# A change to a kernel

A Trainium2 kernel in Tile for eight cores. Each change is traced through the code before it is run; then its result is given, and at the end why.

## The inputs

From the reference program:

~~~python
D_MODEL = 1024
BATCH = 1
SEQ = 128
DEPTH = 1
DEC_BATCH = 1
DEC_SEQ = 512
PAST_LEN = 128
GRID_W = 64
D_MIX = D_MODEL
C_CONV = D_MIX // 2
CONV_K = 31
N_HEADS = 4
D_NOPE = 128
D_ROPE = 64
D_V = 128
D_ATT = N_HEADS * D_V
Q_LORA = 384
KV_LORA = 256
IN_COLS = 2 * C_CONV + Q_LORA + KV_LORA + D_ROPE
SPLITS = (2 * C_CONV, 2 * C_CONV + Q_LORA, 2 * C_CONV + Q_LORA + KV_LORA)
N_GROUPS = 4
E_PER_GROUP = 8
N_EXPERTS = N_GROUPS * E_PER_GROUP
TOP_K = 2
D_EXPERT = 256
ROPE_BASE = 10000.0
EPS = 1e-6
Q_BLOCK = 128
ATT_SCALE = (D_NOPE + D_ROPE) ** -0.5
kernel_name = "hymba_conformer_mla_hiermoe_diffusion_step"
_drawn_inputs = setup_float32
def setup_float32(seed: int = 0) -> dict:
    key = jax.random.key(0)
    ks = jax.random.split(key, 32)
    f = jnp.float32
    L, D = DEPTH, D_MODEL
    def nrm(k, shape, scale):
        return jax.random.normal(k, shape, f) * scale
    return {
        "x_prompt": nrm(ks[0], (BATCH, SEQ, D), 1.0),
        "x_sample": nrm(ks[1], (DEC_BATCH, DEC_SEQ, D), 1.0),
        "cache_ckv": nrm(ks[2], (DEC_BATCH, L, PAST_LEN, KV_LORA), 1.0),
        "cache_krope": nrm(ks[3], (DEC_BATCH, L, PAST_LEN, D_ROPE), 1.0),
        "c": nrm(ks[4], (DEC_BATCH, D), 1.0),
        "c_ctx": nrm(ks[5], (D,), 1.0),
        "w_ada": nrm(ks[6], (L, D, 6 * D), 0.5 * D ** -0.5),
        "b_ada": nrm(ks[7], (L, 6 * D), 0.02),
        "g_pre1": 1.0 + nrm(ks[8], (L, D), 0.05),
        "g_post1": 1.0 + nrm(ks[9], (L, D), 0.05),
        "g_pre2": 1.0 + nrm(ks[10], (L, D), 0.05),
        "g_post2": 1.0 + nrm(ks[11], (L, D), 0.05),
        "w_in": nrm(ks[12], (L, D, IN_COLS), D ** -0.5),
        "w_dw": nrm(ks[13], (L, CONV_K, C_CONV), CONV_K ** -0.5),
        "b_dw": nrm(ks[14], (L, C_CONV), 0.02),
        "conv_ln_g": 1.0 + nrm(ks[15], (L, C_CONV), 0.05),
        "conv_ln_b": nrm(ks[16], (L, C_CONV), 0.02),
        "q_norm_g": 1.0 + nrm(ks[17], (L, Q_LORA), 0.05),
        "kv_norm_g": 1.0 + nrm(ks[18], (L, KV_LORA), 0.05),
        "w_uq": nrm(ks[19], (L, Q_LORA, N_HEADS * (D_NOPE + D_ROPE)), Q_LORA ** -0.5),
        "w_ukv": nrm(ks[20], (L, KV_LORA, N_HEADS * (D_NOPE + D_V)), KV_LORA ** -0.5),
        "w_out": nrm(ks[21], (L, D_MIX, D), D_MIX ** -0.5),
        "w_rg": nrm(ks[22], (L, D, N_GROUPS), D ** -0.5),
        "b_rg": nrm(ks[23], (L, N_GROUPS), 0.01),
        "w_re": nrm(ks[24], (L, D, N_EXPERTS), D ** -0.5),
        "b_re": nrm(ks[25], (L, N_EXPERTS), 0.01),
        "w_gate": nrm(ks[26], (L, N_EXPERTS, D, D_EXPERT), D ** -0.5),
        "w_up": nrm(ks[27], (L, N_EXPERTS, D, D_EXPERT), D ** -0.5),
        "w_down": nrm(ks[28], (L, N_EXPERTS, D_EXPERT, D), D_EXPERT ** -0.5),
    }
def setup_float32(seed=0):
    import zlib
    import numpy as np
    out = dict(_drawn_inputs(seed))
    spreads = {}
    factors = {'g_post2': 3.971, 'q_norm_g': 4.838, 'b_re': 3.15}
    for name, (base, spread) in spreads.items():
        noise = np.random.default_rng([zlib.crc32(name.encode()), seed]).standard_normal(out[name].shape)
        drawn = base * np.exp(spread * noise) if base else spread * noise
        out[name] = jnp.asarray(drawn.astype(out[name].dtype))
    for name, factor in factors.items():
        out[name] = (out[name] * factor).astype(out[name].dtype)
    return out
def setup_inputs():
    return {k: jnp.asarray(v).astype(jnp.bfloat16) for k, v in setup_float32(0).items()}
~~~

## The kernel

This version passes the check below. Parts that the changes do not touch are left out, as marked.

~~~python
import ml_dtypes
import numpy as np
import concourse.bass as bass
import concourse.tile as tile
from concourse import mybir
from concourse.libnrt import PhysicalAddress
from concourse.replica_groups import get_dma_mask_from_physical, logical_to_physical_core_id
bf = mybir.dt.bfloat16
f16 = mybir.dt.float16
f32 = mybir.dt.float32
f32r = mybir.dt.float32r
u32 = mybir.dt.uint32
AF = mybir.ActivationFunctionType
OP = mybir.AluOpType
AX = mybir.AxisListType
RG = [list(range(8))]
EPS = 1e-6
SCALE = 192.0 ** -0.5
CAP = 16
def input_shard_spec():
    ax = ("core_a", "core_b", "hbm")
    return {
        "w_ada": (None, ax, None),
        "c": (None, ax),
        "c_ctx": (ax,),
    }
def _const_table():
    t = np.zeros((128, 260), np.float32)
    t[:, 0:128] = np.eye(128)
    t[:80, 128:208] = np.triu(np.ones((80, 80)), 1)
    t[:, 208:224] = np.where(np.arange(16) < CAP, np.arange(16) - 1000, 5000)
    t[:, 224:256] = np.arange(32)
    t[:, 256:260] = np.arange(4)
    return t
PT_W = 140 + 94 + 46
def _core_table():
# ... lines 37 to 40 left out
    for r in range(8):
# ... lines 42 to 46 left out
        for base, pos in ((0, row), (32, col)):
            ang = freqs[:, None] * pos[None, :]
            cos[base : base + 16] = np.cos(ang)
            cos[base + 16 : base + 32] = np.cos(ang)
# ... lines 51 to 74 left out
def kernel(tc, ins, outs):
    nc = tc.nc
    V, A, G, T, SY = nc.vector, nc.scalar, nc.gpsimd, nc.tensor, nc.sync
# ... lines 78 to 89 left out
    ):
        place = {}
        def region(pool, items):
            for nm, o_ in items:
                place[nm] = (pool, o_)
        region(ov1, [("w_inA", 0), ("w_inB", 11264), ("w_adaB", 27648), ("w_adaA", 35840), ("dg", 39936), ("w_g", 0), ("w_u", 16384), ("disp", 39936), ("recv", 48128)]
               + [("sh2r", 64512)] + [(f"ybuf{e}", 56320 + 2048 * e) for e in range(4)] + [(f"yrec{e}", 64512 + 2048 * e) for e in range(4)])
        region(ov2, [("w_out", 0), ("fall", 0), ("qgB", 0), ("ckr_", 768), ("qg_", 1792), ("junk2", 4096)])
# ... lines 98 to 101 left out
        def S(shape, dt, name):
            if name in place:
                pool, o_ = place[name]
                return pool.tile(shape, dt, name=name, offset=o_)
            return sb.tile(shape, dt, name=name)
        def PS(shape, dt=f32, tag="a"):
            return pp.tile(shape, dt, name="ps", tag=tag)
        sync_dep = mybir.DependencyInfo(mybir.DependencyClass.Sync, mybir.DependencyReason.DATA)
        bulk = []
        def load(eng, out, in_, pace=0):
            i = eng.dma_start(out=out, in_=in_)
            if pace:
                if len(bulk) >= pace:
                    tc.add_manual_dep(i.ins, bulk[-pace].name, sync_dep, reason="pace")
                bulk.append(i.ins)
            return i
        with tc.manual_schedule():
# ... lines 119 to 125 left out
            def vload(eng, nm):
                o, n = off[nm]
                eng.dma_start(out=vrow[o : o + n, :], in_=ins[nm][0, :].rearrange("(n p) -> n p", p=128))
# ... lines 129 to 144 left out
            qgB = S([128, 384], bf, "qgB")
            bdr = S([1, 512], bf, "bdr")
            w_out = S([128, 8, 1024], bf, "w_out")
            wrb = S([128, 8, 36], bf, "wrb")
# ... lines 149 to 162 left out
            def window(p, own, lim):
                e0 = (8 - p) // 8
                e7 = (p + 1) // 8
                return nc.s_assert_within(p * own + (e0 * 15 - e7 * 15 - 15), 0, lim)
# ... lines 167 to 170 left out
            SY.dma_start(out=ptab[:], in_=ptab_d[bass.ds(pis, 1), :, :].rearrange("o p f -> p (o f)"))
            idf = ctab[:, 0:128]
            iq16, iota32, iota4 = ctab[0:80, 208:224], ctab[0:80, 224:256], ctab[0:80, 256:260]
            cosT, sinT, cosR, sinR = (rtab[:, 64 * i : 64 * i + 64] for i in range(4))
            hmask = ptab[:, 0:140]
            permS, permP = ptab[0:94, 140:234], ptab[0:46, 234:280]
            zt = S([128, 512], bf, "zt")
            V.memset(zt[:], 0.0)
            def warm(tile_, n):
                for _ in range(n):
                    T.matmul(tile_[:, 0:512], zt[:, 0:128], zt[:], start=True, stop=True, skip_group_check=True)
            def ps2():
                return pp.tile([128, 1024], f32, name="ps2", tag="ps2", bufs=1)
            w0 = ps2()
            warm(w0, 8)
            th = S([128, 2], f32, "th")
            A.activation(th[:], cc2[:], AF.Tanh, scale=0.5)
            sl = S([128, 2], f32, "sl")
            V.scalar_tensor_tensor(sl[:], th[:], 1.0, cc2[:], op0=OP.add, op1=OP.mult)
            s4 = S([128, 4], bf, "s4")
            V.tensor_copy(s4[:, 0:2], sl[:])
            V.tensor_tensor(s4[:, 2:4], sl[:], s4[:, 0:2], op=OP.subtract)
            maA = S([128, 8, 32], f32, "maA")
            maB = S([128, 8, 64], f32, "maB")
            def ada_mm(w, nt, name):
                mp = PS([128, nt, 4], f32, "a")
                for j in range(nt):
                    T.matmul(mp[:, j, :], w[:, 128 * j : 128 * j + 128], s4[:], start=True, stop=True)
                ml = S([128, nt, 2], f32, name + "l")
                mh = S([128, nt, 2], f32, name + "h")
                V.tensor_copy(mh[:], mp[:, :, 0:2])
                i = V.tensor_tensor(ml[:], mp[:, :, 2:4], mh[:], op=OP.add)
                return ml, i
            def ada_red(ma, nt, name):
                red = S([128, nt, 2], f32, name + "r")
                V.reduce_sum(red[:].rearrange("p j v -> p (j v)"), ma[:].rearrange("p r f -> p f r"), axis=AX.X)
                return red
            def gather(cc, i, out, in_, pat="R p f -> S p R f"):
                return cc.remote_dma_broadcast_einops(out, in_, remote_sem=cc.sems[i], repeat=pat)
            mhalf = S([128, 1], f32, "mhalf")
            idb = S([128, 128], bf, "idb")
            idh = S([128, 128], f16, "idh")
            wdT = S([128, 4, 32], bf, "wdT")
            wdTf = S([128, 4, 32], f32, "wdTf")
            dg = S([128, 4, 31, 128], bf, "dg")
            taps = [(c, t) for c in range(4) for t in (0, 8, 16, 24)]
            def diag_g(n):
                for _ in range(n):
                    if taps:
                        c, t = taps.pop(0)
                        m = min(8, 31 - t)
                        G.affine_select(out=dg[:, c, t : t + m, :], in_=wdT[:, c, t : t + m].unsqueeze(2).broadcast_to([128, m, 128]),
                                        pattern=[[0, m], [1, 128]], compare_op=OP.is_equal, fill=0.0, base=0, channel_multiplier=-1)
            def diag_v(n):
                for _ in range(n):
                    if taps:
                        c, t = taps.pop()
                        for i in range(t, min(t + 8, 31)):
                            V.tensor_scalar(dg[:, c, i, :], idb[:], wdTf[:, c, i : i + 1], None, op0=OP.mult)
            junk = S([128, 1024], bf, "junk")
            rstds = []
            with tc.collective(replica_groups=RG, shared_outs=[maA[:]], sems=1) as cc:
                G.memset(mhalf[:], -0.5)
                ss = S([94, 4], f32, "ss")
                rs = S([94, 2], f32, "rs")
                G.memset(ss[:], 0.0)
                blk = S([128, 2, 128], f16, "blk")
                G.memset(blk[:], 0.0)
                blkp = S([128, 192], f16, "blkp")
                G.memset(blkp[:], 0.0)
                mlA, mlA_i = ada_mm(w_adaA, 16, "ma")
                inc = gather(cc, 0, maA[:], mlA[:].rearrange("p j v -> p (j v)"))
                w_in_cols = ((384, 704), (0, 384))
                for j, (c0, c1) in enumerate(w_in_cols):
                    for k in ((0, 2, 8) if j == 0 else (0, 4, 8)):
                        if k == 8:
                            break
                        k1_ = (2 if k == 0 else 8) if j == 0 else k + 4
                        i = load(SY, w_inA[:, k:k1_, c0:c1], w_in_v[:, k:k1_, 1024 + c0 : 1024 + c1])
                        if j == 0 and k == 2:
                            tc.add_manual_dep(i.ins, mlA_i.ins.name, sync_dep, reason="hold")
                    if j == 0:
                        SY.dma_start(out=kvg[:], in_=ins["kv_norm_g"][0, :].unsqueeze(0).broadcast_to([128, 256]))
                        SY.dma_start(out=rtab[:], in_=rtab_d[bass.ds(pis, 1), :, :].rearrange("o p f -> p (o f)"))
                SY.dma_start(out=qgB[:], in_=ins["q_norm_g"][0, :].unsqueeze(0).broadcast_to([128, 384]))
                warm(w0, 2)
                V.tensor_copy(idb[:], idf)
                wdp = PS([128, 4, 32], bf)
                for c in range(4):
                    T.transpose(wdp[:, c, 0:31], wdr[:, 128 * c : 128 * c + 128], idb[0:31, 0:31])
                vt1 = S([128, 56], f32, "vt1")
# ... lines 262 to 271 left out
                for j, (xt, n) in enumerate(((x1, 94), (x2, 46))):
                    A.activation(junk[0:n, 0:512], xt[:, 0:512], AF.Square, accum_out=ss[0:n, j : j + 1])
                    V.scalar_tensor_tensor(junk2[0:n, :], xt[:, 512:1024], 1.0, xt[:, 512:1024], op0=OP.mult, op1=OP.mult, accum_out=ss[0:n, 2 + j : 3 + j])
                V.tensor_scalar(rs[:], ss[:, 2:4], 1.0 / 1024, EPS, op0=OP.mult, op1=OP.add)
                V.scalar_tensor_tensor(rs[:], ss[:, 0:2], 1.0 / 1024, rs[:], op0=OP.mult, op1=OP.add)
                G.tensor_tensor(rs[:], rs[:], mhalf[0:94, :].broadcast_to([94, 2]), op=OP.pow)
                A.copy(vt1[:], vps[:])
                A.activation(wdT[:, :, 0:31], wdp[:, :, 0:31], AF.Copy, scale=0.5)
                A.activation(wdTf[:, :, 0:31], wdp[:, :, 0:31], AF.Copy, scale=0.5)
                def x_diag(rs, n, perm, dh, dl):
                    V.tensor_scalar(dh[:, 0:n], perm, rs, None, op0=OP.mult)
                    V.scalar_tensor_tensor(dl[:], perm, rs, dh[:, 0:n], op0=OP.mult, op1=OP.subtract)
                x_diag(rs[0:94, 0:1], 94, permS, *diag[0])
                x_diag(rs[0:46, 1:2], 46, permP, *diag[1])
                one1b = S([1, 80], bf, "one1b")
                G.memset(one1b[:], 1.0)
                o512b = S([128, 128], bf, "o512b")
                G.memset(o512b[:], 1.0 / 512)
# ... lines 290 to 300 left out
                G.memset(br[:], -1e30)
                G.tensor_copy(idh[:], idf)
                hpx = ps2()
                hp67 = PS([128, 2, 158], f32, "b")
                hpP = PS([128, 8, 62], f32, "b")
                def hps_(d):
                    if d >= 6:
                        return hp67[:, d - 6, :]
                    o_ = 512 * (d // 3) + 158 * (d % 3)
                    return hpx[:, o_ : o_ + 158]
                def xmm(xt, n, tgt, d, dd):
                    T.matmul(tgt, xt[:, 128 * d : 128 * d + 128], dd[0][:], start=True, stop=False, skip_group_check=True)
                    T.matmul(tgt[:, 0:n], xt[:, 128 * d : 128 * d + 128], dd[1][:], start=False, stop=True, skip_group_check=True)
                for d in range(8):
                    xmm(x1, 94, hps_(d), d, diag[0])
# ... lines 316 to 320 left out
            def bv(o_, n):
                return vt1[:, o_ : o_ + n].unsqueeze(2).broadcast_to([128, n, 2])
# ... lines 323 to 329 left out
            with tc.collective(replica_groups=RG, shared_outs=[kS[:], kP[:]], sems=2) as cc:
                redA = ada_red(maA, 16, "ma")
                mA = S([128, 16, 2], f32, "mA")
                V.scalar_tensor_tensor(mA[:], redA[:], 0.5, bv(0, 16), op0=OP.mult, op1=OP.add)
                g1 = S([128, 8, 2], f32, "g1")
                V.scalar_tensor_tensor(g1[:], mA[:, 8:16, :], 1.0, bv(48, 8), op0=OP.add, op1=OP.mult)
                hT = S([128, 8, 140], f16, "hT")
                for d in range(8):
                    V.tensor_scalar(hT[:, d, 0:94], hps_(d)[:, 0:94], g1[:, d, 0:1], mA[:, d, 0:1], op0=OP.mult, op1=OP.add)
                    A.activation(hT[:, d, 94:140], hpP[:, d, 0:46], AF.Identity, scale=g1[:, d, 1:2], bias=mA[:, d, 1:2])
                P80 = S([128, 80], f32, "P80")
                G.tensor_copy(P80[:, 0:64], idf[:, 15:79])
                G.tensor_copy(P80[:, 64:80], idf[:, 109:125])
                P80h = S([128, 80], f16, "P80h")
                G.tensor_copy(P80h[:], P80[:])
                diag_g(1)
                pq = PS([128, 384])
                def kv_mm(k):
                    T.matmul(pkv[:, 0:320], hT[:, k, 0:128], w_inA[:, k, 384:704], start=(k == 0), stop=(k == 7))
                def q_mm(k):
                    T.matmul(pq[:], hT[:, k, 0:128], w_inA[:, k, 0:384], start=(k == 0), stop=(k == 7))
# ... lines 351 to 361 left out
                rsk = S([128, 1], f32, "rsk")
                V.tensor_scalar(rsk[:], ssk[:], 1.0 / 256, EPS, op0=OP.mult, op1=OP.add)
                G.tensor_tensor(rsk[:], rsk[:], mhalf[:], op=OP.pow)
                ssqq = S([128, 1], f32, "ssqq")
# ... lines 366 to 376 left out
                krd = S([128, 2, 64], f16, "krd")
                V.tensor_tensor(krd[:], k1[:].unsqueeze(1).broadcast_to([128, 2, 64]), k2[:].unsqueeze(1).broadcast_to([128, 2, 64]), op=OP.add)
                Dk = S([128, 80], f32, "Dk")
                V.tensor_scalar(Dk[:], P80[:], rsk[:], None, op0=OP.mult)
                wqr = S([128, 3, 2, 4, 64], bf, "wqr")
                uq5 = w_uq[:].rearrange("p k (i c) -> p k i c", i=4)
                G.tensor_copy(wqr[:, :, 0], uq5[:, :, :, 128:192])
                rsq = S([128, 1], f32, "rsq")
                V.tensor_scalar(rsq[:], ssqq[:], 1.0 / 384, EPS, op0=OP.mult, op1=OP.add)
                G.tensor_tensor(rsq[:], rsq[:], mhalf[:], op=OP.pow)
                qg_ = S([128, 384], f32, "qg_")
# ... lines 388 to 393 left out
                cp = PS([128, 3, 80])
                T.matmul(cp[:, 2, :], krd[:].rearrange("p a b -> p (a b)"), P80h[:], start=True, stop=True)
                for c in range(2):
                    T.matmul(cp[:, c, :], ckr_[:, 128 * c : 128 * c + 128], Dk[:], start=True, stop=True)
                sndS = S([128, 3, 64], f16, "sndS")
                sndP = S([128, 3, 16], f16, "sndP")
# ... lines 400 to 403 left out
                for k in range(2, 8, 2):
                    i = load(SY, w_inB[:, k : k + 2, :], w_in_v[:, k : k + 2, 0:1024])
                    if k == 2:
                        tc.add_manual_dep(i.ins, rel.ins.name, sync_dep, reason="hold")
                for q in range(2):
                    load(SY, w_adaB[:, 2048 * q : 2048 * q + 2048], ins["w_ada"][0, :, 2048 + 2048 * q : 4096 + 2048 * q])
                for nm in ("g_post1", "g_pre2", "g_post2", "conv_ln_g", "conv_ln_b"):
                    vload(SY, nm)
                SY.dma_start(out=bdr[:], in_=ins["b_dw"][0:1, :])
                SY.dma_start(out=wrb[:, :, 0:4], in_=ins["w_rg"][0].rearrange("(k p) n -> p k n", p=128))
                SY.dma_start(out=wrb[:, :, 4:36], in_=ins["w_re"][0].rearrange("(k p) n -> p k n", p=128))
# ... lines 415 to 418 left out
                def conv_ps(m):
                    return pa[m // 3][:, m % 3, :]
                def u_conv(k):
                    if not pa:
                        pa.extend(PS([128, 3, 140], f32, "b") for _ in range(3))
                    for m in range(8):
                        T.matmul(conv_ps(m), w_inB[:, k, 128 * m : 128 * m + 128], hT[:, k, :], start=(k == 0 and m % 3 == 0), stop=(k == 7), skip_group_check=True)
                qtp = PS([128, 512], f32, "b")
                warm(qtp, 2)
# ... lines 428 to 433 left out
                Dq = S([128, 80], f32, "Dq")
                V.tensor_scalar(Dq[:], P80[:], rsq[:], None, op0=OP.mult)
                for j in range(3):
                    T.matmul(qtp[:, 80 * j : 80 * j + 80], qg_[:, 128 * j : 128 * j + 128], Dq[:], start=True, stop=True)
                for s0, s1 in ((0, 15), (125, 140)):
                    V.tensor_tensor(hT[:, :, s0:s1], hT[:, :, s0:s1], hmask[:, s0:s1].unsqueeze(1).broadcast_to([128, 8, s1 - s0]), op=OP.mult)
# ... lines 440 to 466 left out
                for j in range(2):
                    s = slice(64 * j, 64 * j + 64)
                    V.tensor_tensor(blk[s, :, 64 * j : 64 * j + 64], q1[s], q2[s], op=OP.add)
                qaS = S([128, 2, 4, 64], f16, "qaS")
                qaP = S([128, 2, 4, 16], f16, "qaP")
                qaps = []
                for c in range(2):
                    qap = PS([128, 4, 80])
                    for h in range(4):
                        T.matmul(qap[:, h, :], wukT[:, h, 128 * c : 128 * c + 128], qnoT[:, h, :], start=True, stop=True)
                    qaps.append(qap)
                A.copy(ctxT[:], cps_[:])
# ... lines 479 to 489 left out
            def vec(nm):
                o, n = off[nm]
                return vt2[:, o - 56 : o - 56 + n]
            def v2(nm):
                return vec(nm).unsqueeze(2).broadcast_to([128, 8, 2])
            kSf = kS[:].rearrange("p a r f -> p a (r f)")
            kPf = kP[:].rearrange("p a r f -> p a (r f)")
            PT = S([128, 5, 256], f16, "PT")
            def scores(i):
                sp_ = ps2()
                for c in range(2):
                    lhs = qaS[:, c, 2 * i : 2 * i + 2, :].rearrange("p a b -> p (a b)")
                    T.matmul(sp_[:, 512:640], lhs, ctxT[:, c, :], start=(c == 0), stop=False)
                    T.matmul(sp_[:, 0:512], lhs, kSf[:, c, :], start=(c == 0), stop=False)
                T.matmul(sp_[:, 512:640], blk[:, i, :], ctxT[:, 2, :], start=False, stop=True)
                T.matmul(sp_[:, 0:512], blk[:, i, :], kSf[:, 2, :], start=False, stop=True)
                return sp_
            def softmax_a(i, sp_):
                mx = S([128, 1], f32, f"mx{i}")
                V.reduce_max(mx[:], sp_[:, 0:640], axis=AX.X)
                V.tensor_scalar(mx[:], mx[:], -SCALE, None, op0=OP.mult)
                P = S([128, 640], f16, f"P{i}")
                sm = S([128, 1], f32, f"sm{i}")
                A.activation(P[:], sp_[:, 0:640], AF.Exp, scale=SCALE, bias=mx[:], accum_out=sm[:])
                return P, sm
            def softmax_b(i, P, sm):
                V.reciprocal(sm[:], sm[:])
                V.tensor_scalar(P[:], P[:], sm[:], None, op0=OP.mult)
            def ptrans(i, P):
                tp = PS([128, 5, 128], f16)
                for t in range(5):
                    T.transpose(tp[:, t, :], P[:, 128 * t : 128 * t + 128], idh[:])
                (A.copy if i else V.tensor_copy)(PT[:, :, 128 * i : 128 * i + 128], tp[:])
            ckr = S([128, 5, 256], f16, "ckr")
            def ktrans(c):
                kp = PS([128, 5, 128], f16)
                for t in range(5):
                    T.transpose(kp[:, t, :], kPf[:, c, :] if t == 4 else kSf[:, c, 128 * t : 128 * t + 128], idh[:])
                A.copy(ckr[:, :, 128 * c : 128 * c + 128], kp[:])
            with tc.collective(replica_groups=RG, shared_outs=[maB[:]], sems=1) as cc:
# ... lines 530 to 533 left out
                for c in range(2):
                    T.matmul(ppx[:], qaP[:, c].rearrange("p a b -> p (a b)"), kPf[:, c, :], start=(c == 0), stop=False)
                for i in range(2):
                    T.matmul(ppx[:], blkp[:, 64 * i : 64 * i + 64], kPf[:, 2, :], start=False, stop=(i == 1))
                mxp = S([64, 1], f32, "mxp")
                V.reduce_max(mxp[:], ppx[:], axis=AX.X)
                V.tensor_scalar(mxp[:], mxp[:], -SCALE, None, op0=OP.mult)
                Pp = S([64, 128], f16, "Pp")
                smp = S([64, 1], f32, "smp")
# ... lines 543 to 545 left out
                V.reciprocal(smp[:], smp[:])
                V.tensor_scalar(Pp[:], Pp[:], smp[:], None, op0=OP.mult)
                u_conv(2)
                u_conv(3)
                sp1 = scores(1)
                P1, sm1 = softmax_a(1, sp1)
                ktrans(1)
                softmax_b(1, P1, sm1)
                ptrans(0, P0)
                tpp = PS([128, 64], f16)
                T.transpose(tpp[:], Pp[:], idh[0:64, 0:64])
                PTp = S([128, 64], f16, "PTp")
                V.tensor_copy(PTp[:], tpp[:])
                u_conv(4)
                u_conv(5)
                mlB, mlB_i = ada_mm(w_adaB, 32, "mb")
                incB = gather(cc, 0, maB[:], mlB[:].rearrange("p j v -> p (j v)"))
                diag_g(6)
                for q in (3, 0, 1):
                    i = load(SY, w_out[:, 2 * q : 2 * q + 2, :], w_out_v[:, 2 * q : 2 * q + 2, :])
                    if q == 3:
                        tc.add_manual_dep(i.ins, mlB_i.ins.name, sync_dep, reason="hold")
                def expert_w(nm, e):
                    return ins[nm][0, bass.ds(e, 1)].rearrange("o (k p) n -> p (o k) n", p=128)
                for e in range(4):
                    load(SY, w_g[:, e], expert_w("w_gate", pis * 4 + e))
                    load(SY, w_u[:, e], expert_w("w_up", pis * 4 + e))
                for e in range(2):
                    load(SY, w_d[:, e], expert_w("w_down", pis * 4 + e))
                diag_v(1)
                ptrans(1, P1)
                u_conv(6)
                u_conv(7)
                olp = PS([128, 2, 256])
                for c in range(2):
                    for t in range(5):
                        lhs = ctx[:, 128 * c : 128 * c + 128] if t == 4 else ckr[:, t, 128 * c : 128 * c + 128]
                        T.matmul(olp[:, c, :], lhs, PT[:, t, :], start=(t == 0), stop=(t == 4))
                olpp = PS([128, 2, 64])
                for c in range(2):
                    T.matmul(olpp[:, c, :], ckr[:, 4, 128 * c : 128 * c + 128], PTp[:], start=True, stop=True)
                olT = S([128, 2, 256], f16, "olT")
                olTp = S([128, 2, 64], f16, "olTp")
                hc = S([128, 4, 5, 46], f16, "hc")
                def win(v):
                    p_, f_ = v.ap
                    return bass.AP(v.tensor, v.offset, [p_, [16 * f_[0], 4], [f_[0], 46]])
                for c in range(4):
                    tg = S([128, 140], f32, f"tg{c}")
                    A.activation(tg[:], conv_ps(4 + c), AF.Tanh, scale=0.5)
                    V.scalar_tensor_tensor(hc[:, c, 0:4, :], win(tg[:, 0:94]), 1.0, win(conv_ps(c)[:, 0:94]), op0=OP.add, op1=OP.mult)
                    V.scalar_tensor_tensor(hc[:, c, 4, :], tg[:, 94:140], 1.0, conv_ps(c)[:, 94:140], op0=OP.add, op1=OP.mult)
                A.copy(olT[:], olp[:])
                A.copy(olTp[:], olpp[:])
                A.preload_act_table_set("natural_log_exp_and_others")
                mix = S([128, 8, 80], f16, "mix")
                diag_g(len(taps))
                cvps = [PS([128, 2, 80]) for _ in range(2)]
                def conv_taps(c):
                    for t in range(31):
                        T.matmul(cvps[c // 2][:, c % 2, :], dg[:, c, t, :], hc[:, c, :, t : t + 16], start=(t == 0), stop=False)
                    T.matmul(cvps[c // 2][:, c % 2, :], bdr[:, 128 * c : 128 * c + 128], one1b[:], start=False, stop=True)
                hvr = S([128, 4, 80], f16, "hvr")
                hv = S([128, 4, 80], f32, "hv")
                conv_taps(0)
                vt2 = S([128, 32], f32, "vt2")
                vps2 = PS([128, 88], bf)
                T.transpose(vps2[:], vrow[0:88, :], idb[0:88, 0:88])
                A.copy(vt2[:], vps2[:, 56:88])
                atp = PS([128, 4, 80])
                for h in range(4):
                    for o_, n, src in ((0, 64, olT), (64, 16, olTp)):
                        for c in range(2):
                            wv = w_ukv[:, c, 256 * h + 128 : 256 * h + 256]
                            T.matmul(atp[:, h, o_ : o_ + n], wv, src[:, c, n * h : n * h + n], start=(c == 0), stop=(c == 1))
                A.copy(mix[:, 4:8, :], atp[:])
                conv_taps(1)
                A.copy(hv[:, 0:2], cvps[0][:])
                V.tensor_copy(hvr[:, 0:2], cvps[0][:])
                cc.wait_inc(cc.sems[0], incB, acquire=[maB[:]])
            G.tensor_copy(wr[:, :, 0:4], wrb[:, :, 0:4])
            G.tensor_copy(wr[:, :, 8:40], wrb[:, :, 4:36])
            G.tensor_copy(br[:, 0:4], brb[:, 0:4])
            G.tensor_copy(br[:, 8:40], brb[:, 4:36])
            lgB = S([128, 4, 80], f32, "lgB")
            G.tensor_scalar(lgB[:], vec("conv_ln_g").unsqueeze(2).broadcast_to([128, 4, 80]), 1.0, None, op0=OP.mult)
            lbB = S([128, 4, 80], f32, "lbB")
            G.tensor_scalar(lbB[:], vec("conv_ln_b").unsqueeze(2).broadcast_to([128, 4, 80]), 1.0, None, op0=OP.mult)
            redB = ada_red(maB, 32, "mb")
            mB = S([128, 32, 2], f32, "mB")
            V.scalar_tensor_tensor(mB[:], redB[:], 0.5, bv(16, 32), op0=OP.mult, op1=OP.add)
            gp1 = S([128, 8, 2], f32, "gp1")
            V.tensor_tensor(gp1[:], mB[:, 0:8, :], v2("g_post1"), op=OP.mult)
            g2 = S([128, 8, 2], f32, "g2")
            V.scalar_tensor_tensor(g2[:], mB[:, 16:24, :], 1.0, v2("g_pre2"), op0=OP.add, op1=OP.mult)
            gp2 = S([128, 8, 2], f32, "gp2")
            V.tensor_tensor(gp2[:], mB[:, 24:32, :], v2("g_post2"), op=OP.mult)
            def bcast(src, name):
                t = S([128, 8, 80], f32, name)
                G.tensor_copy(t[:, :, 0:64], src[:, :, 0:1].broadcast_to([128, 8, 64]))
                G.tensor_copy(t[:, :, 64:80], src[:, :, 1:2].broadcast_to([128, 8, 16]))
                return t
            gp1B = bcast(gp1[:], "gp1B")
            g2B = bcast(g2[:], "g2B")
            sh2B = bcast(mB[:, 8:16, :], "sh2B")
            gp2B = bcast(gp2[:], "gp2B")
            ltri = S([80, 97], bf, "ltri")
            G.memset(ltri[:, 80:97], 1.0)
            V.tensor_copy(ltri[:, 0:80], ctab[0:80, 128:208])
            stt = S([128, 320], bf, "stt")
            G.tensor_copy(stt[:, 0:256], ckr[:, 4, :])
            krp = PS([128, 64], f16)
            T.transpose(krp[:], kPf[0:64, 2, :], idh[0:64, 0:64])
            V.tensor_copy(stt[:, 256:320], krp[:])
            SY.dma_start(out=out_ckv[0, 0], in_=stt[:, 0:256])
            SY.dma_start(out=out_kr[0, 0], in_=stt[:, 256:320])
            conv_taps(2)
            conv_taps(3)
            V.tensor_copy(hvr[:, 2:4], cvps[1][:])
            A.copy(hv[:, 2:4], cvps[1][:])
            H = [slice(0, 4), slice(4, 8)]
            C2 = [slice(0, 2), slice(2, 4)]
            ops = [PS([128, 4, 80], f32, "b") for _ in range(2)]
            def out_proj(a, ms):
                for m in ms:
                    for d in range(4):
                        T.matmul(ops[a][:, d, :], w_out[:, m, 512 * a + 128 * d : 512 * a + 128 * d + 128], mix[:, m, :],
                                 start=(m == 4 and d == 0), stop=(m == 3), skip_group_check=True)
            lnp = PS([128, 80])
            for c in range(4):
                T.matmul(lnp[:], o512h[:], hvr[:, c, :], start=(c == 0), stop=(c == 3))
            V.tensor_tensor(hv[:], hv[:], lnp[:].unsqueeze(1).broadcast_to([128, 4, 80]), op=OP.subtract)
            sqc = S([128, 4, 80], bf, "sqc")
            A.activation(sqc[:], hv[:], AF.Square)
            hg = S([128, 4, 80], f32, "hg")
            V.tensor_tensor(hg[:], hv[:], lgB[:], op=OP.mult)
            out_proj(0, (4, 5))
            lvp = PS([128, 80])
            for c in range(4):
                T.matmul(lvp[:], o512b[:], sqc[:, c, :], start=(c == 0), stop=(c == 3))
            lrs = S([128, 80], f32, "lrs")
            A.activation(lrs[:], lvp[:], AF.Ln, bias=epsc[:])
            A.activation(lrs[:], lrs[:], AF.Exp, scale=-0.5)
            A.preload_act_table_set("silu_and_others")
            out_proj(0, (6, 7))
            out_proj(1, (4, 5, 6, 7))
            gpr = S([80, 1024], f32, "gpr")
            x1r = S([80, 1024], f32, "x1r")
            sh2r = S([80, 1024], bf, "sh2r")
            def rows_t(src, tags):
                rps = [PS([80, 512], f32, t) for t in tags]
                for i in range(8):
                    T.transpose(rps[i // 4][:, 128 * (i % 4) : 128 * (i % 4) + 128], src[:, i, :], idf)
                return rps
            def rows_e(rps, dst):
                for g in range(2):
                    A.copy(dst[:, 512 * g : 512 * g + 512], rps[g][:])
            lcp = PS([80, 40])
            for k in range(8):
                T.matmul(lcp[:], sh2B[:, k, :], wr[:, k, :], start=(k == 0), stop=False)
            T.matmul(lcp[:], one1[:, 0:80], br[:], start=False, stop=True)
            for h in C2:
                V.tensor_tensor(hg[:, h], hg[:, h], lrs[:].unsqueeze(1).broadcast_to([128, 2, 80]), op=OP.mult)
                V.tensor_tensor(hg[:, h], hg[:, h], lbB[:, h], op=OP.add)
                A.activation(mix[:, h], hg[:, h], AF.Silu)
            A.preload_act_table_set("natural_log_exp_and_others")
# ... lines 712 to 734 left out
            for h in H:
                (V if h == H[1] else G).tensor_tensor(x1T[:, h], x1T[:, h], xT[:, h], op=OP.add)
                A.activation(sqb[:, h], x1T[:, h], AF.Square)
            for h in H:
                V.tensor_tensor(t2[:, h], x1T[:, h], g2B[:, h], op=OP.mult)
            lp = PS([80, 40])
            def logits(ks):
                for k in ks:
                    T.matmul(lp[:], t2[:, k, :], wr[:, k, :], start=(k == 0), stop=(k == 7))
# ... lines 744 to 751 left out
            lg = S([80, 40], f32, "lg")
            V.scalar_tensor_tensor(lg[:], lp[:], r2[:], lcs[:], op0=OP.mult, op1=OP.add)
            h2r = S([80, 1024], bf, "h2r")
            hrp = rows_t(t2, "bb")
            rows_e(gps, gpr)
            for g in range(2):
                gs = slice(512 * g, 512 * g + 512)
                A.activation(h2r[:, gs], hrp[g][:], AF.Copy, scale=r2[:])
                G.tensor_tensor(h2r[:, gs], h2r[:, gs], sh2r[:, gs], op=OP.add)
            gm8 = S([80, 8], f32, "gm8")
            V.max(gm8[:], lg[:, 0:8])
# ... lines 763 to 766 left out
            el = S([80, 4, 8], f32, "el")
            V.scalar_tensor_tensor(el[:], gneg[:].unsqueeze(2).broadcast_to([80, 4, 8]), -1e30, lg[:, 8:40].rearrange("p (a b) -> p a b", a=4), op0=OP.mult, op1=OP.add)
            elf = el[:].rearrange("p a b -> p (a b)")
            em8 = S([80, 8], f32, "em8")
# ... lines 771 to 775 left out
            mb = S([80, 32], bf, "mb")
            V.tensor_tensor(mb[:], m12[:, 0], m12[:, 1], op=OP.add)
            posp = PS([97, 32])
            xps_ = [PS([80, 512], f32, "b") for _ in range(2)]
            def x1_rows(g):
                for i in range(4):
                    T.transpose(xps_[g][:, 128 * i : 128 * i + 128], x1T[:, 4 * g + i, :], idf)
            x1_rows(0)
            T.matmul(posp[:], ltri[:], mb[:], start=True, stop=True)
            x1_rows(1)
            A.copy(x1r[:, 0:512], xps_[0][:])
# ... lines 787 to 797 left out
            pos = S([80, 32], f32, "pos")
            V.scalar_tensor_tensor(pos[:], mb[:], -1000.0, posp[0:80, :], op0=OP.mult, op1=OP.add)
            Sd = S([80, 4, 8, 16], bf, "Sd")
            posv = pos[:].rearrange("p (r e) -> p e r", e=4)
            def slots(e):
                V.tensor_tensor(Sd[:, e], posv[:, e].unsqueeze(2).broadcast_to([80, 8, 16]), iq16.unsqueeze(1).broadcast_to([80, 8, 16]), op=OP.is_equal)
# ... lines 804 to 815 left out
            with tc.collective(replica_groups=RG, shared_outs=[recv[:]], sems=5) as cc:
                incs = []
                def dispatch(e, c0, n, i):
                    dp = PS([128, n, 128], f32, "a" if i % 2 else "b")
                    for d in range(n):
                        T.matmul(dp[:, d, :], h2r[:, 128 * (c0 + d) : 128 * (c0 + d) + 128], Sd[:, e].rearrange("p r q -> p (r q)"), start=True, stop=True)
                    return (A.copy if i % 2 else V.tensor_copy)(dispv[:, e, :, c0 : c0 + n, :], dp[:].rearrange("p d (r s) -> p r d s", r=8))
                def send_x(e, c0, n, i):
                    incs.append(cc.remote_dma_broadcast_einops(rcv[:, e, :, c0 : c0 + n, :].rearrange("p r d s -> p r (d s)"), dispv[:, e, :, c0 : c0 + n, :].rearrange("p r d s -> p r (d s)"),
                                                               remote_sem=cc.sems[i], rearrange="R P S F -> S P R F"))
# ... lines 826 to 831 left out
                for e in range(1, 4):
# ... lines 833 to 835 left out
                    if e == 2:
                        for e_ in range(2, 4):
                            i = load(SY, w_d[:, e_], expert_w("w_down", pis * 4 + e_))
                            if e_ == 2:
                                tc.add_manual_dep(i.ins, last.ins.name, sync_dep, reason="hold")
                V.tensor_copy(cntf[:], posp[96:97, :])
                V.scalar_tensor_tensor(cntf[:], cntf[:], 32.0, iota32[0:1, :], op0=OP.mult, op1=OP.add)
                V.max(cn8[:, 0:8], cntf[:])
                V.tensor_copy(cnt[:, 0:8], cn8[:, 0:8])
                gtop = S([80, 1], f32, "gtop")
                V.reciprocal(gtop[:], gsum[:])
                A.preload_act_table_set("silu_and_others")
                V.tensor_scalar(ee[:], ee[:], 1.0, None, op0=OP.add)
                ew1 = S([80, 1], f32, "ew1")
                V.reciprocal(ew1[:], ee[:])
# ... lines 851 to 853 left out
                gat = S([80, 32], f32, "gat")
                V.tensor_scalar(gat[:], m12[:, 0], ew1[:], None, op0=OP.mult)
                V.scalar_tensor_tensor(gat[:], m12[:, 1], ew2[:], gat[:], op0=OP.mult, op1=OP.add)
                Sg = S([80, 4, 8, 16], bf, "Sg")
                V.tensor_tensor(Sg[:], Sd[:],
# ... lines 859 to 866 left out
            yrec = [S([128, 1024], bf, f"yrec{e}") for e in range(4)]
            hps = [None] * 4
            def gate_up(e):
                hps[e] = PS([128, 4, 128])
                for h in range(2):
                    for w, wt in enumerate((w_g, w_u)):
                        for m in range(2):
                            for k in range(4 * h, 4 * h + 4):
                                T.matmul(hps[e][:, 2 * w + m, :], wt[:, e, k, 128 * m : 128 * m + 128], rcv[:, e, :, k, :],
                                         start=(k == 0 and w == 0 and m == 0), stop=(k == 7), skip_group_check=True)
            def glu(e):
                sg = S([128, 2, 128], f32, f"sg{e}")
                A.activation(sg[:], hps[e][:, 0:2, :], AF.Silu)
                he = S([128, 2, 128], bf, f"he{e}")
                V.tensor_tensor(he[:], sg[:], hps[e][:, 2:4, :], op=OP.mult)
                return he
            with tc.collective(replica_groups=RG, shared_outs=[t[:] for t in yrec], sems=5) as cc:
                def send_y(e, i, cs):
                    return cc.remote_dma_broadcast_einops(yrec[e][:, cs], ybuf[e][:, cs], remote_sem=cc.sems[i], rearrange="R (S q) d -> S (R q) d")
                def down(e, he):
                    out = []
                    w = 256 if e == 3 else 512
                    for n in range(1024 // w):
                        cs = slice(w * n, w * n + w)
                        yp = PS([128, w], f32, "a" if e == 3 and n % 2 else "b")
                        for m in range(2):
                            T.matmul(yp[:], he[:, m, :], w_d[:, e, m, cs], start=(m == 0), stop=(m == 1))
                        (A.copy if n % 2 else V.tensor_copy)(ybuf[e][:, cs], yp[:])
                        if e == 3 and n % 2:
                            out.append(send_y(e, 3 + n // 2, slice(512 * (n // 2), 512 * (n // 2) + 512)))
                    return out or [send_y(e, e, slice(0, 1024))]
# ... lines 898 to 911 left out
                def combine(e):
                    for n in range(2):
                        T.matmul(yps[n][:], SgT[:, e, :], yrec[e][:, 512 * n : 512 * n + 512], start=(e == 0), stop=(e == 3))
# ... lines 915 to 917 left out
                OVER = 32 * (CAP + 1)
                over = nc.values_load(cnt[0:1, 0:1], min_val=0, max_val=32 * 81)
                with tc.If(over >= OVER):
                    V.match_replace(out=cntf[:], in_to_replace=cn8[:, 0:8], in_values=cntf[:], imm_value=-1.0)
                    V.max(cn8[:, 8:16], cntf[:])
                    V.tensor_copy(cnt[:, 8:16], cn8[:, 8:16])
                    V.tensor_scalar(nov[:], cn8[:], float(OVER), None, op0=OP.is_ge)
                    V.reduce_sum(cntf[:, 0:1], nov[:], axis=AX.X)
                    V.tensor_copy(novi[:], cntf[:, 0:1])
                    V.tensor_scalar(cnt[:], cnt[:], 31, None, op0=OP.bitwise_and)
                    n_over = nc.values_load(novi[0:1, 0:1], min_val=0, max_val=16)
                    hTo = sqb
# ... lines 930 to 933 left out
                    with tc.For_i(0, n_over, 1) as j:
# ... lines 935 to 939 left out
                        hpo = PS([128, 4, 80], f32, "b")
                        for w, wt in enumerate((w_g, w_u)):
                            for m in range(2):
                                for k in range(8):
                                    T.matmul(hpo[:, 2 * w + m, :], wt[:, b, k, 128 * m : 128 * m + 128], hTo[:, k, :], start=(k == 0), stop=(k == 7))
                        sgo = t2[:, 2 * b : 2 * b + 2, :]
                        A.activation(sgo, hpo[:, 0:2, :], AF.Silu)
                        heo = sqc[:, 2 * (b % 2) : 2 * (b % 2) + 2, :]
                        V.tensor_tensor(heo, sgo, hpo[:, 2:4, :], op=OP.mult)
                        for n in range(2):
# ... lines 950 to 952 left out
                            V.scalar_tensor_tensor(yov[:, 512 * n : 512 * n + 512], ypo[:], gov[:, bass.ds(e, 1)], yov[:, 512 * n : 512 * n + 512],
                                                   op0=OP.mult, op1=OP.add)
                A.preload_act_table_set("natural_log_exp_and_others")
                for n in range(2):
                    T.matmul(yps[n][:], idb[0:80, 0:80], yov[:, 512 * n : 512 * n + 512], start=False, stop=False)
                cc.wait_inc(cc.sems[2], incs[2], acquire=[yrec[2][:]])
                combine(2)
# ... lines 960 to 965 left out
            for n in range(2):
                A.activation(junk[0:80, 512 * n : 512 * n + 512], yps[n][:], AF.Square, accum_out=ssy[:, n : n + 1])
            V.tensor_scalar(rsb_[:], ssy[:, 0:1], 1.0 / 1024, EPS, op0=OP.mult, op1=OP.add)
            def gscale(j):
                c = 256 * (j % 2)
                V.tensor_tensor(gpr[:, 256 * j : 256 * j + 256], yps[j // 2][:, c : c + 256], gpr[:, 256 * j : 256 * j + 256], op=OP.mult)
# ... lines 972 to 980 left out
            def to_rank(arm, rank):
                node = arm.node_id_4
                dst = logical_to_physical_core_id(arm.logical - arm.logical % 8 + rank, node)
                src = logical_to_physical_core_id(arm.logical, node)
                return PhysicalAddress.from_phys(dst, node_id=node), get_dma_mask_from_physical(src, dst)
            with tc.collective(replica_groups=RG, shared_outs=[fall[:]], sems=len(pieces)) as cc:
                for c0, w in pieces:
                    cs = slice(c0, c0 + w)
                    if c0 == 512:
                        gscale(3)
                    V.scalar_tensor_tensor(fin[:, cs], gpr[:, cs], rsy[:], x1r[:, cs], op0=OP.mult, op1=OP.add)
                for arm in tc.SwitchCoreId([mybir.EngineType.Pool, mybir.EngineType.SP, mybir.EngineType.Activation], n=128):
                    rank = arm.logical % 8
                    pa, mask = to_rank(arm, 0)
                    if rank:
                        for j, (c0, w) in enumerate(pieces):
                            cc.remote_dma(falls[j][:, rank, :], fin[:, c0 : c0 + w], remote_sem=cc.sems[j],
                                          pid=pa.pnc, routing_id=pa.rid, dma_engine_mask=mask)
                    else:
                        cc.wait_entry_barrier(synchronizes=[])
                        for c0 in (0, 512):
# ... lines 1002 to 1013 left out
~~~

## The check

Each version is built for the chip and then run in the instruction-level simulator with its race detector on. The run must end, and the outputs must be finite and agree with the reference within bounds. A version can fail by a data race, a semaphore race, a deadlock, NaN or inf, wrong values, a read of memory that it has not written, or a refusal by the build. The simulator fills memory that was never written with NaN and refuses most reads of bytes that still belong to an earlier tile. Tile gives a tile its slot at its first write; tiles of one tag take their slots in the order in which the code first writes them, while other ready work may be reordered; a deadlock over slots is found when the kernel is built.

## Change 1, to the kernel above

~~~diff
--- before.py
+++ after.py
@@ -213,7 +213,7 @@
             wdT = S([128, 4, 32], bf, "wdT")
             wdTf = S([128, 4, 32], f32, "wdTf")
             dg = S([128, 4, 31, 128], bf, "dg")
-            taps = [(c, t) for c in range(4) for t in (0, 8, 16, 24)]
+            taps = [(c, t) for c in range(3) for t in (0, 8, 16, 24)]
             def diag_g(n):
                 for _ in range(n):
                     if taps:
@@ -590,11 +590,24 @@
                 def win(v):
                     p_, f_ = v.ap
                     return bass.AP(v.tensor, v.offset, [p_, [16 * f_[0], 4], [f_[0], 46]])
-                for c in range(4):
+                for c in (3, 0, 1, 2):
                     tg = S([128, 140], f32, f"tg{c}")
                     A.activation(tg[:], conv_ps(4 + c), AF.Tanh, scale=0.5)
                     V.scalar_tensor_tensor(hc[:, c, 0:4, :], win(tg[:, 0:94]), 1.0, win(conv_ps(c)[:, 0:94]), op0=OP.add, op1=OP.mult)
                     V.scalar_tensor_tensor(hc[:, c, 4, :], tg[:, 94:140], 1.0, conv_ps(c)[:, 94:140], op0=OP.add, op1=OP.mult)
+                NV = 22
+                accs = [S([128, 5, 16], f32, f"acc{j}") for j in range(3)]
+                for t in range(31):
+                    on_v = t < NV
+                    acc = accs[t % 2 if on_v else 2]
+                    src, wt = hc[:, 3, :, t : t + 16], wdTf[:, 3, t : t + 1]
+                    if t in (0, 1, NV):
+                        (V if on_v else G).tensor_scalar(acc[:], src, wt, None, op0=OP.mult)
+                    elif on_v:
+                        V.scalar_tensor_tensor(acc[:], src, wt, acc[:], op0=OP.mult, op1=OP.add)
+                    else:
+                        G.scalar_tensor_tensor(acc[:], src, wt, acc[:], op0=OP.mult, op1=OP.add)
+                V.tensor_tensor(accs[0][:], accs[0][:], accs[1][:], op=OP.add)
                 A.copy(olT[:], olp[:])
                 A.copy(olTp[:], olpp[:])
                 A.preload_act_table_set("natural_log_exp_and_others")
@@ -660,7 +673,9 @@
             SY.dma_start(out=out_ckv[0, 0], in_=stt[:, 0:256])
             SY.dma_start(out=out_kr[0, 0], in_=stt[:, 256:320])
             conv_taps(2)
-            conv_taps(3)
+            T.matmul(cvps[1][:, 1, :], bdr[:, 384:512], one1b[:], start=True, stop=False)
+            for j in (2, 0):
+                T.matmul(cvps[1][:, 1, :], idf, accs[j][:].rearrange("p a b -> p (a b)"), start=False, stop=(j == 0))
             V.tensor_copy(hvr[:, 2:4], cvps[1][:])
             A.copy(hv[:, 2:4], cvps[1][:])
             H = [slice(0, 4), slice(4, 8)]
~~~

### Trace

1. The hunks, in order.
   - Hunk 1: `taps` ranges over `c in range(3)`, so 12 entries instead of 16. It touches `dg` and the work of `diag_g` and `diag_v`.
   - Hunk 2a: the gating loop visits `c` as 3, 0, 1, 2. It touches `tg{c}`, `hc` and the `pa` banks.
   - Hunk 2b: new `accs`, three [128, 5, 16] f32 tiles `acc0`, `acc1`, `acc2`. There are 31 tap operations split over V and G at `NV = 22`, then an add of `acc1` into `acc0`.
   - Hunk 3: `conv_taps(3)` becomes one bias matmul and two f32 identity matmuls into `cvps[1][:, 1, :]`.

2. Does any read of `dg[:, 3]` survive? The printed reader is `T.matmul(..., dg[:, c, t, :], ...)` in `conv_taps(c)`, called for 0, 1 and 2 only. `diag_g` pops from the front and `diag_v(1)` from the back, if an entry is left; for the last entry, (2, 24), `range(24, 31)` gives seven taps. `diag_g(len(taps))` drains whatever is left before `conv_taps(0)`. Both helpers test `if taps`, so an early empty list does nothing. All of blocks 0 to 2 are written, whatever number of calls sits in omitted lines.

3. Does the unwritten quarter of `dg` disturb the overlays? `dg` is 4·31·128·2 = 31744 bytes at 39936, ending at 71680; block 3 starts at 63744. `sh2r` and `yrec0` at 64512 lie in it. The tile keeps its shape and offset, and its release depends on every accessor of the tile, so the later occupants still follow the last `conv_taps(2)` read. The later tiles write their own bytes. No stale read follows.

4. The reordered gating loop. First trip, c = 3: A reads `conv_ps(7)` = `pa[2][:, 1]`, V reads `conv_ps(3)` = `pa[1][:, 0]`. Next, c = 0: A reads `conv_ps(4)` = `pa[1][:, 1]`, V reads `pa[0][:, 0]`. Last, c = 2: A reads `conv_ps(6)` = `pa[2][:, 0]`, V reads `pa[0][:, 2]`. Can the c = 0 ACT read of `pa[1]` meet the c = 3 Vector read of that same bank? The Trainium skill's PSUM page says two engines on one bank and quadrant collide, reads included. Tile serializes a same-bank pair of two engines within a tensor, and `pa[1]` is one tile, so a wait orders them. Each `tg{c}` has its own name and its write precedes its reads. All four `hc` blocks are written by the end.

5. The tap loop by hand. `src = hc[:, 3, :, t:t+16]` is [128, 5, 16]; at t = 30 it covers columns 30 to 45 of 46. `wdTf[:, 3, t:t+1]` at t = 30 is column 30, the last of `0:31` that A wrote with `scale=0.5`, equal to the half scale in `wdT`.
   - t = 0: V `tensor_scalar` writes `acc0`. t = 1: V writes `acc1`.
   - t = 2: V updates `acc0`, which t = 0 wrote. t = 21: V updates `acc1`.
   - t = 22: G `tensor_scalar` initializes `acc2`. t = 23 to 30: G updates it, eight times.
   The first use of every accumulator is a plain write, so no NaN fill enters. V takes 22 taps, G nine: 31 in all.

6. Same-engine chains: each update reads an accumulator an earlier update wrote, and on V `acc0` and `acc1` alternate. The Trainium skill's Vector page warns that DRAIN alone does not make such a read safe; here Tile tracks the RAW dependencies through the tiles and emits semaphores. The in-place input and output have identical addresses, f32, unit step; the two-input instruction has no 2-port mode. Both SBUF tensor inputs start at partition 0, so the quadrant hang condition does not apply. The G chain stays on each core's own 16 partitions.

7. Are the operands legal on G? `hc` is f16 in SBUF, `wdTf` f32 [128, 1], `acc2` f32 in SBUF; nothing is in PSUM. The existing code prints `G.tensor_scalar` with an immediate and `G.tensor_tensor`, but no `G.scalar_tensor_tensor` and no pointer scalar on G. The Trainium skill does not say whether GpSimd accepts the scalar-tensor-tensor form. It describes GpSimd as running elementwise arithmetic in software, and names no refusal. This remains the one open point; no printed line makes it a fault.

8. Can the new waits form a cycle? G waits for V's `hc[:, 3]`, then runs its nine taps. V's `hc` needs A's `tg` and PE's `u_conv(7)`, both issued earlier. PE's `conv_taps(0)` needs `dg` from G. Nothing in V's 22 taps needs PE work after `u_conv(7)`. `gather(cc, 0, ...)` for `maB` is issued before the taps. The edges run one way.

9. The PE replacement. `bdr[:, 384:512]` is [1, 128] against `one1b` [1, 80]: the same bias slice as c = 3 had. `start=True` there clears bits over the whole bank of `cvps[1]`, in which block 0 lives. Would that lose `conv_taps(2)`? That group ended with `stop=True` before and gets no further matmul; the clear touches bits and not data. Block 1 then gets `accs[2]` with `stop=False` and `accs[0]` with `stop=True`. The bits for its 80 columns were set by the bias matmul, so both add.

10. Operands of those matmuls: `idf = ctab[:, 0:128]` is the identity, also used for f32 transposes of `x1T`, with f32 `accs[j]` as the moving operand; `cp` already multiplies f32 `Dk`. The f32 pair is consistent within each matmul, while the bf16 bias writes the same f32 PSUM. Output [128, 80] matches (5·16) flattened, in the order `hc[:, c, :, t:t+16]` gave. `ctab`'s allocation line is omitted, yet `ctab` feeds f32 work elsewhere.

11. Is every partial sum included once? `V.tensor_tensor(accs[0], accs[0], accs[1])` folds `acc1`, then j = 2 and j = 0 add `acc2` and `acc0`. Bias is added once. The sum equals the old convolution of block 3, with f32 weights instead of bf16 ones. `cvps[1]` is first written by `conv_taps(2)` as before, so tag `a` keeps its order. SBUF growth is three tiles of 320 bytes; the total cannot be formed.

12. Weighing: no printed line yields a race, a cycle, a stale read or a wrong sum. The riskiest new access is PE's read of `accs[2]`, written on G; it is closed by the t = 22 write and Tile's dependency on the t = 30 update. The residual risk is a build refusal of `G.scalar_tensor_tensor`. The forecast is a pass.

Verdict before the run: it passes the check (chance of passing: 66 in 100).

### Result

The version was refused by the build.

~~~text
ValueError: I-890: Engine Pool is invalid for TensorScalarPtr instruction. Must be DVE. A scalar_tensor_tensor runs only on the Vector engine (DVE), and the compiler refuses the program. Use nc.vector.scalar_tensor_tensor
~~~

## Trying a fix

Step 7 left this point open. Pool is `G`; the refused `scalar_tensor_tensor` is the `else` branch, reached for t = 23 to 30. Those eight updates need a product and an add as separate Pool operations. Moving them to `V` would undo the split at `NV`.

~~~diff
--- before.py
+++ after.py
@@ -597,4 +597,5 @@
                     V.scalar_tensor_tensor(hc[:, c, 4, :], tg[:, 94:140], 1.0, conv_ps(c)[:, 94:140], op0=OP.add, op1=OP.mult)
                 NV = 22
+                gtap = S([128, 5, 16], f32, "gtap")
                 accs = [S([128, 5, 16], f32, f"acc{j}") for j in range(3)]
                 for t in range(31):
@@ -607,5 +608,6 @@
                         V.scalar_tensor_tensor(acc[:], src, wt, acc[:], op0=OP.mult, op1=OP.add)
                     else:
-                        G.scalar_tensor_tensor(acc[:], src, wt, acc[:], op0=OP.mult, op1=OP.add)
+                        G.tensor_scalar(gtap[:], src, wt, None, op0=OP.mult)
+                        G.tensor_tensor(acc[:], acc[:], gtap[:], op=OP.add)
                 V.tensor_tensor(accs[0][:], accs[0][:], accs[1][:], op=OP.add)
                 A.copy(olT[:], olp[:])
~~~

Each product is written to `gtap` before the f32 add reads it, and Tile orders the reuse, so `acc2` still gets its nine taps. The refused form has no other printed use on `G`. Two risks remain: `G.tensor_scalar` with a [128, 1] scalar may be refused too, though the message names only the other form, and `gtap` adds 320 bytes per partition to a total that cannot be formed. A pass is likely. Chance of passing: 80 in 100.

The patched version passed the check.

The run confirms that a Pool `tensor_scalar` with a [128, 1] scalar and a Pool `tensor_tensor` are accepted, and that `gtap` fits; the patched version was not run on a chip. The forecast's "the message names only the other form" is inexact, since the message also names "TensorScalarPtr". The patch cures the fault and keeps the whole split. It gives up the fused update: t = 23 to 30 take sixteen Pool operations, through one shared `gtap`.

## Why change 1 failed

The rule comes from the message: a `scalar_tensor_tensor` is accepted on the Vector engine alone. It concerns the instruction form; shapes, dtypes and ordering play no part in it. Before the change, each printed use of that form was on `V`, and the whole convolution ran as matmuls on `T`, so no tap update needed a form for Pool.

On a chip. The build refuses this version, so no program exists and nothing reaches a chip.

The trace in hindsight. Step 7 went wrong. It noticed that the printed kernel has no `G.scalar_tensor_tensor`, then closed with "no printed line makes it a fault", treating a missing refusal as permission. It also argued from GpSimd running elementwise work in software, which says nothing about which instruction forms the build accepts on that engine.

The printed code gave a hint: every `scalar_tensor_tensor` shown before the change is on `V`, including small ones such as those on `rs` and `gat`, while `G` carries `tensor_tensor`, `tensor_scalar`, `tensor_copy`, `memset` and `affine_select`. That pattern is evidence and not the rule. Step 7's other doubt, a pointer scalar on `G`, proved harmless: the patched version keeps `wt` as the scalar of a Pool `tensor_scalar` and passes.

Step 9's claim about the second `start=True` in `cvps[1]` stands by the PSUM page of the Trainium skill: it clears bits and keeps the data of the finished group. The count in step 5 is right. Step 12 named the refusal as the residual risk, yet forecast a pass.

To carry over. When a change moves an operation to another engine, check that exact instruction form against the engines the build allows; `scalar_tensor_tensor` is refused on Pool and belongs on the Vector engine.
